# A change to a kernel

A Trainium2 kernel in Tile. Each change is traced through the code before it is run; then its result is given, and at the end why.

## The inputs

From the reference program:

~~~python
D_MODEL = 1024
BATCH = 1
SEQ = 512
DEPTH = 1
DEC_BATCH = 8
DEC_SEQ = 4
PAST_LEN = 256
PAGE_SIZE = 128
D_CONV = 512
CONV_WIDTH = 3
N_HEADS = 8
HEAD_DIM = 64
D_ATTN = N_HEADS * HEAD_DIM
Q_BLOCK = 128
N_GROUPS = 4
EXPERTS_PER_GROUP = 4
N_EXPERTS = N_GROUPS * EXPERTS_PER_GROUP
TOP_K = 2
D_EXPERT = 512
LN_EPS = 1e-5
DEEPNORM_ALPHA = (2 * DEPTH) ** 0.25
DEEPNORM_BETA = (8 * DEPTH) ** -0.25
N_IN = 3 * D_CONV + 3 * D_ATTN + N_HEADS + 2 * D_MODEL
SPLIT_POINTS = (D_CONV, 2 * D_CONV, 3 * D_CONV,
                3 * D_CONV + D_ATTN, 3 * D_CONV + 2 * D_ATTN, 3 * D_CONV + 3 * D_ATTN,
                3 * D_CONV + 3 * D_ATTN + N_HEADS, 3 * D_CONV + 3 * D_ATTN + N_HEADS + D_MODEL)
kernel_name = 'hybrid_conv_fox_hmoe_decode_step'
_drawn_inputs = setup_inputs
def setup_inputs(seed: int = 0) -> dict:
    key = jax.random.key(seed)
    ks = jax.random.split(key, 24)
    n_pages = PAST_LEN // PAGE_SIZE
    n_used = DEC_BATCH * n_pages
    n_pool = n_used + (n_used + 3) // 4
    f32 = jnp.float32
    nrm = lambda k, shape, s: jax.random.normal(k, shape, f32) * s
    page_table = jax.random.permutation(ks[0], n_pool)[:n_used].reshape(DEC_BATCH, n_pages).astype(jnp.int32)
    return {
        'x_prompt': nrm(ks[1], (BATCH, SEQ, D_MODEL), 1.0),
        'x_sample': nrm(ks[2], (DEC_BATCH, DEC_SEQ, D_MODEL), 1.0),
        'cache_k': nrm(ks[3], (DEPTH, n_pool, PAGE_SIZE, N_HEADS, HEAD_DIM), 1.0),
        'cache_v': nrm(ks[4], (DEPTH, n_pool, PAGE_SIZE, N_HEADS, HEAD_DIM), 1.0),
        'cache_logf': jax.nn.log_sigmoid(3.0 + nrm(ks[5], (DEPTH, n_pool, PAGE_SIZE, N_HEADS), 1.0)),
        'state_conv': nrm(ks[6], (DEPTH, DEC_BATCH, CONV_WIDTH - 1, D_CONV), 0.5),
        'page_table': page_table,
        'w_in': nrm(ks[7], (DEPTH, D_MODEL, N_IN), D_MODEL ** -0.5),
        'b_f': 3.0 + nrm(ks[8], (DEPTH, N_HEADS), 0.5),
        'conv_w': nrm(ks[9], (DEPTH, CONV_WIDTH, D_CONV), 0.5),
        'w_conv_out': nrm(ks[10], (DEPTH, D_CONV, D_MODEL), D_CONV ** -0.5),
        'w_attn_out': nrm(ks[11], (DEPTH, D_ATTN, D_MODEL), D_ATTN ** -0.5),
        'w_o': nrm(ks[12], (DEPTH, D_MODEL, D_MODEL), DEEPNORM_BETA * D_MODEL ** -0.5),
        'ln1_g': 1.0 + nrm(ks[13], (DEPTH, D_MODEL), 0.05),
        'ln1_b': nrm(ks[14], (DEPTH, D_MODEL), 0.02),
        'w_group': nrm(ks[15], (DEPTH, D_MODEL, N_GROUPS), D_MODEL ** -0.5),
        'w_router': nrm(ks[16], (DEPTH, D_MODEL, N_EXPERTS), D_MODEL ** -0.5),
        'w1': nrm(ks[17], (DEPTH, N_EXPERTS, D_MODEL, D_EXPERT), D_MODEL ** -0.5),
        'w3': nrm(ks[18], (DEPTH, N_EXPERTS, D_MODEL, D_EXPERT), D_MODEL ** -0.5),
        'w2': nrm(ks[19], (DEPTH, N_EXPERTS, D_EXPERT, D_MODEL), DEEPNORM_BETA * D_EXPERT ** -0.5),
        'ln2_g': 1.0 + nrm(ks[20], (DEPTH, D_MODEL), 0.05),
        'ln2_b': nrm(ks[21], (DEPTH, D_MODEL), 0.02),
    }
def setup_inputs(seed=0):
    import zlib
    import numpy as np
    out = dict(_drawn_inputs(seed))
    spreads = {}
    factors = {'cache_logf': 4.753, 'ln2_b': 2.755}
    for name, (base, spread) in spreads.items():
        noise = np.random.default_rng([zlib.crc32(name.encode()), seed]).standard_normal(out[name].shape)
        drawn = base * np.exp(spread * noise) if base else spread * noise
        out[name] = __import__('jax').numpy.asarray(drawn.astype(out[name].dtype))
    for name, factor in factors.items():
        out[name] = (out[name] * factor).astype(out[name].dtype)
    return out
~~~

## The kernel

This version passes the check below. Parts that the changes do not touch are left out, as marked.

~~~python
from contextlib import ExitStack
import concourse.bass as bass
import concourse.tile as tile
from concourse import mybir
from concourse._compat import with_exitstack
from concourse.masks import make_identity
import concourse._compat as _compat
def _quiet(msg, *args, **kwargs):
    kwargs.pop("level", None)
_compat.warn_once_per_call_stack = _quiet
_compat.log.warn_once_per_call_stack = _quiet
F32 = mybir.dt.float32
F32R = mybir.dt.float32r
BF = mybir.dt.bfloat16
F16 = mybir.dt.float16
I32 = mybir.dt.int32
AF = mybir.ActivationFunctionType
ALU = mybir.AluOpType
AX = mybir.AxisListType.X
PSUM = bass.MemoryType.PSUM
D = 1024
NPR = 512
NSM = 32
T = NPR + NSM
HT = T // 2
NT = 5
NH = 8
HD = 64
PG = 128
NE = 16
NG = 4
EG = 4
NR = NG + NE
DE = 512
EPS = 1e-5
ALPHA = 2.0 ** 0.25
CAP = 96
BIG = 1.0e30
FAR = 1024.0
NRB = 2
NPRE = 6
UN0 = 2
SB = 3
NE0 = 2
TAIL = """add01 mean0- square0- add11 mean1- square1- add20 add21 mean2- square2- inverse0- factor0p norm_pool0-
# ... lines 46 to 48 left out
WB = 4
KC = 2
ORDER = (4, 0, 1, 2, 3)
RING = ["pre"] * NPRE + ["rawb"] * NRB + ["raw"] * 2 + ["half"] * 6
LAG = 2
MID = 4
FIRST = (1, 2, 3, 0, 4)
WARM = 8
HOLDO = 1
WS = 1
XF = 3
QK0 = 5
QK1 = 4
WX = 1
WU = 1
XW = 3
CW = 3
X1Q = "gggaa"
ACQ = "gggaa"
# ... lines 68 to 70 left out
PM = 2
ZPE = (3, 4)
AHEAD = 5
THR0 = 16
YB = 2
NXG = 3
VW = 260
LATE = (15, 16, 17)
ACTU = (13, 14)
C_XC, C_BG, C_CG, C_Q, C_K, C_V, C_FG, C_GA, C_GB = 0, 512, 1024, 1536, 2048, 2560, 3072, 3080, 4104
@with_exitstack
def layer_kernel(ctx: ExitStack, tc: tile.TileContext, i_, o_):
    nc = tc.nc
    mm = nc.tensor.matmul
    x_p = i_["x_prompt"].rearrange("a s d -> (a s) d")
    x_s = i_["x_sample"].rearrange("a s d -> (a s) d")
    ck_rows = i_["cache_k"].rearrange("l n p h d -> (l n p) (h d)")
    cv_rows = i_["cache_v"].rearrange("l n p h d -> (l n p) (h d)")
    cf_rows = i_["cache_logf"].rearrange("l n p h -> (l n) (p h)")
    n_rows = ck_rows.shape[0]
    n_pool = cf_rows.shape[0]
    st_rows = i_["state_conv"].rearrange("l n r c -> (l n r) c")
    ptab = i_["page_table"]
# ... lines 94 to 112 left out
    def rows_of(t):
        return 128 if t < 4 else NSM
    x1d = tc.dram_tile([T, D], F32, name="x1d")
    acc = tc.dram_tile([T, D], F32, name="acc")
    cdr = tc.dram_tile([NH, NPR], F32, name="cdr")
    const = ctx.enter_context(tc.tile_pool(name="const", bufs=1))
    base_p = ctx.enter_context(tc.tile_pool(name="basep", bufs=1))
    psum = ctx.enter_context(tc.tile_pool(name="psum", bufs=1, space=PSUM))
    ph1 = ExitStack()
    p1 = ph1.enter_context(tc.tile_pool(name="p1", bufs=1))
    pha = ExitStack()
    pa = pha.enter_context(tc.tile_pool(name="pa", bufs=1, side="right"))
    def half(name, shape, dt=F32):
        return base_p.tile(shape, dt, name=name, tag="half", bufs=6)
    def halves_of(name, shape, dt=F32):
        return [half(f"{name}{a}", shape, dt) for a in range(2)]
    def ps_mm(name):
        return psum.tile([128, 2, 512], F32, name=name, tag="mm", bufs=2)
    def ps_s(name):
        return psum.tile([128, 512], F32, name=name, tag="s", bufs=2)
    def ps_t(name):
        return psum.tile([128, 4, 128], F32, name=name, tag="t", bufs=1)
    def ps_o(name):
        return psum.tile([128, 4, 128], F32, name=name, tag="o", bufs=1)
    def split(src, shape, name, eng=None):
        h = base_p.tile(shape, F32R, name=name + "h", tag="wh", bufs=WB)
        l = base_p.tile(shape, F32R, name=name + "l", tag="wl", bufs=WB)
        nc.scalar.activation(h, src, AF.Copy)
        (eng or nc.vector).tensor_sub(l, src, h.bitcast(F32))
        return h, l
    def mm3(out, ah, al, bh, bl, first, last):
        mm(out, al, bh, start=first, stop=False)
        mm(out, ah, bl, start=False, stop=False)
        return mm(out, ah, bh, start=False, stop=last)
    onesb = const.tile([128, 128], BF, name="onesb")
# ... lines 148 to 151 left out
    ident = const.tile([128, 128], F32, name="ident")
    make_identity(nc, ident)
    def f8(name, dt=F32, shape=None):
        return p1.tile(shape or [128, 4, T], dt, name=name, tag="f8", bufs=5)
    def raw_tile(name, w=256):
        return base_p.tile([128, 8, w], F32, name=name, tag="raw", bufs=2)
    def raw_in(c0, name, w=256):
        r = raw_tile(name, w)
        raw_ins.append(nc.sync.dma_start(r, w_in[:, :, c0:c0 + w]))
        return r
    raw_ins = []
    xa = [f8(f"xa{a}", shape=[128, 2, D]) for a in range(3)]
    def x_in(t):
        n = rows_of(t)
        nc.sync.dma_start(xa[t // 2][:n, t % 2], x_p[t * 128:(t + 1) * 128, :] if t < 4 else x_s)
    x_in(0)
    rv = [raw_tile("wv0", VW)]
    for a in range(2):
        nc.sync.dma_start(rv[0][:, 4 * a:4 * a + 4], w_in[:, 4 * a:4 * a + 4, C_V:C_V + VW])
    x_in(1)
    x_in(2)
    x_in(3)
    x_in(4)
    rv.append(raw_in(C_V + VW, "wv1", VW))
    bfb = pa.tile([128, NH], F32, name="bfb")
    nc.gpsimd.dma_start(bfb, i_["b_f"].to_broadcast([128, NH]))
    cw = p1.tile([128, 3, 4], F32, name="cw")
    nc.gpsimd.dma_start(cw, i_["conv_w"].rearrange("l j (f p) -> p (l j) f", p=128),
                        allow_slow_non_contiguous=True)
    st_sb = p1.tile([16, 512], F32, name="st_sb", tag="stsb")
    nc.gpsimd.dma_start(st_sb, st_rows)
    ptb = pa.tile([128, 16], I32, name="ptb")
    nc.gpsimd.dma_start(ptb, ptab.rearrange("n j -> (n j)").unsqueeze(0).to_broadcast([128, 16]))
    pt16 = pa.tile([16, 1], I32, name="pt16")
    for j in range(2):
        nc.gpsimd.dma_start(pt16[8 * j:8 * j + 8, :], ptab[:, j:j + 1])
    wrr = const.tile([128, 8, NR], F32, name="wrr")
    nc.gpsimd.dma_start(wrr[:, :, :NG], w_g)
    nc.gpsimd.dma_start(wrr[:, :, NG:], w_r)
    gb = const.tile([128, 2, 8], F32, name="gb")
    for a, nm_ in enumerate(("ln1_g", "ln1_b")):
        nc.gpsimd.dma_start(gb[:, a], i_[nm_].rearrange("l (k p) -> p (l k)", p=128),
                            allow_slow_non_contiguous=True)
    xth = halves_of("xth", [128, 4, T], F32R)
    xtl = halves_of("xtl", [128, 4, T], F32R)
    def x_feat(t):
        n = rows_of(t)
        cs = slice(t * 128, t * 128 + n)
        pm = ps_mm("xT").rearrange("p a (k c) -> p (a k) c", k=4)
        for k in range(8):
            nc.tensor.transpose(pm[:, k, :n], xa[t // 2][:n, t % 2, k * 128:(k + 1) * 128], ident[:n, :n])
        kk = (slice(0, 4), slice(4, 8))
        done = [nc.scalar.activation(xth[a][:, :, cs], pm[:, kk[a], :n], AF.Copy) for a in range(2)]
        done += [nc.vector.tensor_sub(xtl[a][:, :, cs], pm[:, kk[a], :n], xth[a][:, :, cs].bitcast(F32))
                 for a in range(2)]
        if t == NT - 1:
            nc.vector.tensor_copy(smp, pm[:, :, :n])
        return done
    smp = pa.tile([128, 8, NSM], F32, name="smp")
    sel = const.tile([128, NSM], F32, name="sel")
    halves = [(0, slice(0, HT)), (1, slice(HT, T))]
    def sample_rows(name, smp, w_of, n, part):
        pm = ps_mm(name)
        for i in range(2):
            for c in range(4):
                k = 2 * c + i
                mm(pm[32 * c:32 * c + 32, 0, :n], smp[:, k], w_of(k), start=i == 0, stop=i == 1,
                   skip_group_check=True)
        nc.scalar.activation(part[:, :n], pm[:, 0, :n], AF.Copy)
        mm(pm[:NSM, 1, :n], sel, part[:, :n], start=True, stop=True)
        return pm[:NSM, 1, :n]
    v = pa.tile([128, NT, 512], F32, name="v")
    zf = pa.tile([128, NT, NH], F32, name="zf")
    nc.gpsimd.memset(zf[:, 4], 0.0)
    xs = [x_feat(0)]
    x0 = xs[0]
    nc.vector.tensor_reduce(sel, ident.rearrange("p (c j) -> p j c", c=4), axis=AX, op=ALU.add)
    for un in range(2):
        hl = []
        for a in (0, 3, 6):
            with ExitStack() as st:
                if un or a:
                    for i in x0[1::2]:
                        st.enter_context(tc.issue_after(i.ins))
                hl.append(split(rv[un][:, a:min(a + 3, 8)], [128, min(3, 8 - a), VW], "wv"))
        def w_of(k):
            return hl[k // 3][0][:, k % 3], hl[k // 3][1][:, k % 3]
        for t in (range(NT) if un == 0 else (4, 0, 1, 2, 3)):
            n = rows_of(t)
            if un == 0 and t + 1 < NT and t:
                xs.append(x_feat(t + 1))
                x0 = xs[min(t + 1, XW)]
            if t < 4:
                pm = ps_mm("pv")
                ts = slice(t * 128, t * 128 + n)
                for k in range(8):
                    if (un, t, k) == (0, 0, XF):
                        xs.append(x_feat(1))
                        x0 = xs[min(1, XW)]
                    mm3(pm[:n, 0, :VW], xth[k // 4][:, k % 4, ts], xtl[k // 4][:, k % 4, ts], *w_of(k), k == 0, k == 7)
                pv = pm[:n, 0, :VW]
            else:
                part = pa.tile([128, VW], F32, name="vpart", tag="at_t", bufs=2)
                pv = sample_rows("pvs", smp, lambda k: rv[un][:, k], VW, part)
            if un == 0:
                nc.scalar.activation(v[:n, t, :VW], pv, AF.Copy)
            else:
                nc.scalar.activation(v[:n, t, VW:], pv[:, :512 - VW], AF.Copy)
                nc.vector.tensor_add(zf[:n, t], pv[:, 512 - VW:], bfb[:n])
    nc.gpsimd.dma_start(vp_o.rearrange("(t p) c -> p t c", p=128), v[:, :4])
    nc.gpsimd.dma_start(vs_o, v[:NSM, 4])
    zz = zf.rearrange("p t h -> p (t h)")
    lft = pa.tile([128, NT, NH], F32, name="lft")
    def fs(name):
        return pa.tile([128, NT * NH], F32, name=name)
    az, ez, u, lu = fs("az"), fs("ez"), fs("uz"), fs("lu")
    nc.scalar.activation(az, zz, AF.Abs)
    nc.scalar.activation(ez, az, AF.Exp, scale=-1.0)
    nc.vector.tensor_scalar(u, ez, 1.0, None, op0=ALU.add)
    ln_done = nc.scalar.activation(lu, u, AF.Ln)
    wtab = const.tile([128, 1], F32, name="wtab")
    if WX:
        with tc.issue_after(ln_done.ins):
            nc.scalar.activation(wtab, az[:, 0:1], AF.Exp, scale=0.0)
    nc.vector.tensor_scalar(lu, lu, 1e-30, None, op0=ALU.add)
    nc.vector.tensor_scalar(u, u, 1.0, 1e-30, op0=ALU.subtract, op1=ALU.add)
    nc.vector.reciprocal(u, u)
    nc.vector.tensor_mul(lu, lu, u)
    nc.vector.tensor_mul(lu, lu, ez)
    nc.vector.scalar_tensor_tensor(lft.rearrange("p t h -> p (t h)"), zz, 0.0, lu, op0=ALU.min, op1=ALU.subtract)
    nc.gpsimd.dma_start(fp_o.rearrange("(t p) h -> p t h", p=128), lft[:, :4])
    nc.gpsimd.dma_start(fs_o, lft[:NSM, 4])
    held = ExitStack()
    held.enter_context(tc.issue_after(xs[CW][-1].ins))
    identb = const.tile([128, 128], BF, name="identb")
    nc.vector.tensor_copy(identb, ident)
    ones = pa.tile([128, 288], F32, name="ones")
    nc.gpsimd.memset(ones, 1.0)
    upto = pa.tile([128, 128], F32, name="upto")
    nc.gpsimd.affine_select(upto, ones[:, :128], pattern=[[1, 128]], compare_op=ALU.is_ge, fill=0.0,
                            base=0, channel_multiplier=-1)
    upto4 = pa.tile([NSM, NSM], F32, name="upto4")
# ... lines 294 to 296 left out
    cmask = pa.tile([128, 128], BF, name="cmask")
# ... lines 298 to 300 left out
    later = pa.tile([128, 128], F32, name="later")
    nc.gpsimd.affine_select(later, ones[:, :128], pattern=[[-1, 128]], compare_op=ALU.is_gt, fill=0.0,
                            base=0, channel_multiplier=1)
    before = const.tile([128, 128], BF, name="before")
    nc.gpsimd.affine_select(before, ones[:, :128], pattern=[[1, 128]], compare_op=ALU.is_gt, fill=0.0,
                            base=0, channel_multiplier=-1)
    rsel = pa.tile([NH, 4, NH, 4], F32, name="rsel")
# ... lines 308 to 310 left out
    prow = const.tile([128, 1], I32, name="prow")
    nc.gpsimd.iota(prow, pattern=[[0, 1]], base=0, channel_multiplier=1)
    pcol = const.tile([128, 1], F32, name="pcol")
    nc.vector.tensor_copy(pcol, prow)
    slot = const.tile([128, CAP], BF, name="slot")
    nc.gpsimd.iota(slot, pattern=[[1, CAP]], base=1, channel_multiplier=0,
                   allow_small_or_imprecise_dtypes=True)
    rn = pa.tile([128, 2], F32, name="rn")
    rni = pa.tile([128, 2], I32, name="rni")
# ... lines 320 to 322 left out
    coln = p1.tile([128, 2, 8, 4], F32, name="coln", tag="trc", bufs=2)
# ... lines 324 to 327 left out
    smask = pa.tile([128, 2, 32], BF, name="smask")
    for g in range(2):
        a = p1.tile([128, 32], F32, name="sma", tag="tra", bufs=2)
        b = p1.tile([128, 32], F32, name="smb", tag="trb", bufs=2)
        nc.vector.tensor_scalar(a, coln[:, 0].rearrange("p a b -> p (a b)"), -4.0 * g, rn[:, 0:1],
                                op0=ALU.add, op1=ALU.is_equal)
        nc.vector.tensor_scalar(b, coln[:, 1].rearrange("p a b -> p (a b)"), rn[:, 1:2], None,
                                op0=ALU.is_le)
        nc.vector.tensor_mul(a, a, b)
        nc.vector.tensor_scalar(smask[:, g], a, 1.0, BIG, op0=ALU.subtract, op1=ALU.mult)
    pgi = pa.tile([128, 16], I32, name="pgi")
# ... lines 339 to 341 left out
    def page(rows, x, slot_):
        nc.gpsimd.indirect_dma_start(out=pages[slot_ // 4][:, slot_ % 4], out_offset=None, in_=rows,
                                     in_offset=bass.IndirectOffsetOnAxis(ap=pgi[:, x:x + 1], axis=0))
    for x in range(8):
        page(ck_rows, x, x)
    def proj_steps(wh, wl, box, name="pj"):
        pm = ps_mm(name)
        for hf, cs in halves:
            for k in range(8):
                mm3(pm[:, hf, :HT], wh[:, k], wl[:, k], xth[k // 4][:, k % 4, cs], xtl[k // 4][:, k % 4, cs], k == 0, k == 7)
                if k == 3:
                    yield
            if hf == 0:
                yield
        box.append(pm[:, :, :HT])
    def proj(wh, wl):
        box = []
        for _ in proj_steps(wh, wl, box):
            pass
        return box[0]
    def h2(ap):
        return ap.rearrange("p (a b) -> p a b", a=2)
    def cols(raw, c, name):
        return split(raw[:, :, c * 128:(c + 1) * 128], [128, 8, 128], name)
    qT, kT = f8("qT"), f8("kT")
    def qk_steps(un):
        raws = [raw_in(c0 + 256 * un, "wqk") for c0 in (C_Q, C_K)]
        for c in range(2):
            for dst, raw, sc in ((qT, raws[0], HD ** -0.5), (kT, raws[1], 1.0)):
                box = []
                yield from proj_steps(*cols(raw, c, "wqk"), box)
                nc.scalar.activation(h2(dst[:, 2 * un + c]), box[0], AF.Copy, scale=sc)
                yield
    stT = p1.tile([128, 4, 16], F32, name="stT")
    ych, ycl = f8("ych", F32R), f8("ycl", F32R)
    ctl = p1.tile([128, 4, 2 + 16], F32, name="ctl")
    def conv_steps():
        for un in range(2):
# ... lines 380 to 383 left out
            for c in range(2):
# ... lines 385 to 387 left out
                cg = p1.tile([128, T], F32, name="cg", tag="tra", bufs=2)
# ... lines 389 to 393 left out
                U = p1.tile([128, 2 + NPR + 48], F32, name="U", tag="trb", bufs=2)
# ... lines 395 to 401 left out
                V = p1.tile([128, T], F32, name="V", tag="trc", bufs=2)
# ... lines 403 to 415 left out
            for c in range(2):
# ... lines 417 to 419 left out
                V = vs[c]
# ... lines 421 to 424 left out
    def run(gen, n=10 ** 9):
        for _ in range(n):
            if next(gen, run) is run:
                return
# ... lines 429 to 437 left out
    cq = pa.tile([128, 4, NH], F32, name="cq")
    nc.vector.tensor_copy(cq.rearrange("p t h -> p (t h)"), cpv[:, :32])
    esb = pa.tile([NH, NSM], F32, name="esb")
# ... lines 441 to 444 left out
    nege = pa.tile([NH, NSM], F32, name="nege")
# ... lines 446 to 454 left out
    cc = p1.tile([NH, NPR], F32, name="cc", tag="stsb")
# ... lines 456 to 458 left out
    def later_steps():
        yield from qk_steps(1)
        yield from conv_steps()
    rest = later_steps()
    OT = f8("OT")
    ckbs = {}
    qks = {}
    def scores(pr, i):
        if i == 0:
            ckbs[pr] = pa.tile([128, 2, NPR], F32, name="ckb", tag="ckb", bufs=2)
            for hh in range(2):
                nc.gpsimd.dma_start(ckbs[pr][:, hh], cdr[2 * pr + hh:2 * pr + hh + 1, :].to_broadcast([128, NPR]))
        if i == 1:
            h_ = base_p.tile([128, 2, NPR], F32R, name="qkh", tag="wh", bufs=WB)
            l_ = base_p.tile([128, 2, NPR], F32R, name="qkl", tag="wl", bufs=WB)
# ... lines 474 to 478 left out
        nm = pa.tile([128, 3, 2], F32, name="nm", tag="nm", bufs=4)
        out = []
        for hh in range(2):
            rs = slice(64 * hh, 64 * hh + 64)
            S = ps_s("S")
# ... lines 484 to 493 left out
            tt = pa.tile([128, 512], F32, name="at_t", tag="at_t", bufs=2)
# ... lines 495 to 497 left out
            pp = pa.tile([128, 512], F32, name="at_p", tag="at_p", bufs=4)
# ... lines 499 to 505 left out
    def weights_t(i, pp):
        ptp = ps_mm("ptp")
        for hh in range(2):
            for j in range(i + 1):
                nc.tensor.transpose(ptp[:, hh, j * 128:(j + 1) * 128], pp[hh][:, j * 128:(j + 1) * 128], ident)
        pt = pa.tile([128, 2, 512], F32, name="at_pt", tag="at_pt", bufs=2)
        n = 128 * (i + 1)
        nc.scalar.activation(pt[:, :, :n], ptp[:, :, :n], AF.Copy)
        return pt
    def values(pr, i, pt):
        po = (ps_t if i % 2 else ps_o)("po")[:, 0]
        for j in range(i + 1):
            for hh in range(2):
                h = 2 * pr + hh
                mm(po[64 * hh:64 * hh + 64], v[:, j, h * HD:(h + 1) * HD], pt[:, hh, j * 128:(j + 1) * 128],
                   start=j == 0, stop=j == i, skip_group_check=True)
        nc.scalar.activation(OT[:, pr, i * 128:(i + 1) * 128], po, AF.Copy)
    jobs = [(pr, i) for pr in range(4) for i in range(4)]
    pp = scores(*jobs[0])
    for x, (pr, i) in enumerate(jobs):
        if x == 13:
            lg = pa.tile([16, PG, NH], F32, name="lg", tag="ckb", bufs=2)
# ... lines 528 to 539 left out
    lt = pa.tile([128, 16, NH], F32, name="lt", tag="lt")
# ... lines 541 to 547 left out
    dd = pa.tile([128, 2, 64], F32, name="dd", tag="dd")
    nc.vector.tensor_copy(dd, dps[:, 0].rearrange("p (a b) -> p a b", a=2))
    for g in range(2):
        tg = NPR + 16 * g
        qbd = pa.tile([128, 4, 4, 32], F32, name="qbd", tag="at_t", bufs=2)
        nc.gpsimd.memset(qbd, 0.0)
        for pr in range(4):
            for hh in range(2):
                rs = slice(64 * hh, 64 * hh + 64)
                c0 = (2 * pr + hh) * 4
                nc.vector.tensor_copy(qbd[rs, pr, :, c0:c0 + 4],
                                      qT[rs, pr, tg:tg + 16].rearrange("p (n q) -> p n q", q=4))
        eqr = pa.tile([NH, 4, NH, 4], F32, name="eqr", tag="eqr")
# ... lines 561 to 564 left out
        dde = pa.tile([128, 2, 32, 4], F32, name="dde", tag="dde")
# ... lines 566 to 568 left out
        S = ps_s("Ss")
# ... lines 570 to 574 left out
        for j in range(2):
            mm(S[:, j * 128:(j + 1) * 128], dde[:, j].rearrange("p a b -> p (a b)"), ident, start=j == 0, stop=False,
               skip_group_check=True)
        for x in range(8):
            n, j = x // 2, x % 2
            kps = (ps_t if x % 2 else ps_o)("kps")
            for pr in range(4):
                nc.tensor.transpose(kps[:, pr], pages[x // 4][:, x % 4, pr * 128:(pr + 1) * 128], ident)
            page(cv_rows, 8 * g + x, x)
            kt = pa.tile([128, 4, 128], F32, name="kt", tag="at_pt", bufs=2)
            nc.scalar.activation(kt, kps, AF.Copy)
            run(rest, 1)
            for pr in range(4):
# ... lines 588 to 590 left out
        nm = pa.tile([128, 3], F32, name="nms", tag="nm", bufs=4)
        nc.vector.tensor_reduce(nm[:, 0:1], S[:, :288], axis=AX, op=ALU.max, negate=True)
        pp = pa.tile([128, 288], F32, name="sp", tag="at_t", bufs=2)
        nc.scalar.activation(pp, S[:, :288], AF.Exp, bias=nm[:, 0:1], accum_out=nm[:, 1:2])
        nc.vector.reciprocal(nm[:, 2:3], nm[:, 1:2])
        if WS and g == 1:
            nc.scalar.activation(wtab, nm[:, 1:2], AF.Sigmoid, scale=0.0)
        run(rest, 2)
        ptp = ps_t("sptp")
        for j in range(2):
            nc.tensor.transpose(ptp[:, j], pp[:, j * 128:(j + 1) * 128], ident)
        nc.tensor.transpose(ptp[:NSM, 2], pp[:, 256:288], ident)
        pt = pa.tile([128, 3, 128], F32, name="spt", tag="at_pt", bufs=2)
        nc.vector.tensor_copy(pt[:, :2], ptp[:, :2])
        nc.vector.tensor_copy(pt[:NSM, 2], ptp[:NSM, 2])
        run(rest, 1)
        po = ps_o("spo").rearrange("p a b -> p (a b)")
        for j in range(2):
            for n in range(4):
# ... lines 610 to 615 left out
        so = pa.tile([128, 512], F32, name="so", tag="at_p", bufs=4)
        nc.vector.tensor_scalar(so, po, nm[:, 2:3], None, op0=ALU.mult)
        run(rest, 1)
        sot = ps_t("sot")
        for pr in range(4):
            nc.tensor.transpose(sot[:, pr], so[:, pr * 128:(pr + 1) * 128], ident)
        sov = sot.rearrange("p a (n h q) -> p a n h q", n=4, h=NH)
        ov = OT[:, :, tg:tg + 16].rearrange("p a (n q) -> p a n q", q=4)
        for pr in range(4):
            for hh in range(2):
                rs = slice(64 * hh, 64 * hh + 64)
                nc.vector.tensor_copy(ov[rs, pr], sov[rs, pr, :, 2 * pr + hh])
        if g == 0:
            run(rest, 6)
    for t in range(NT):
        n = rows_of(t)
        kps = (ps_t if t % 2 else ps_o)("kout")
        for pr in range(4):
            nc.tensor.transpose(kps[:n, pr], kT[:, pr, t * 128:t * 128 + n], ident)
        ko = pa.tile([128, 4, 128], F32, name="ko", tag="at_pt", bufs=2)
        ko_last = nc.scalar.activation(ko[:n], kps[:n], AF.Copy)
        dst = kp_o[t * 128:(t + 1) * 128, :] if t < 4 else ks_o
        nc.gpsimd.dma_start(dst, ko[:n].rearrange("p a b -> p (a b)"))
        run(rest, 1)
    run(rest)
    cps = ps_t("cps")
    for f in range(4):
        nc.tensor.transpose(cps[:2, f], ctl[:, f, 0:2], ident)
    cpo = p1.tile([2, 512], F32, name="cpo", tag="tra", bufs=2)
    nc.vector.tensor_copy(cpo, cps[:2].rearrange("p a b -> p (a b)"))
    nc.gpsimd.dma_start(cp_o, cpo)
    cps = ps_o("cps2")
    for f in range(4):
        nc.tensor.transpose(cps[:16, f], ctl[:, f, 2:], ident)
    cso = p1.tile([16, 512], F32, name="cso", tag="tra", bufs=2)
    cso_last = nc.vector.tensor_copy(cso, cps[:16].rearrange("p a b -> p (a b)"))
    nc.gpsimd.dma_start(cs_o, cso)
    def raw_4k(src, name, tag="raw"):
        r = base_p.tile([128, 4, 512], F32, name=name, tag=tag, bufs=2)
        nc.sync.dma_start(r, src)
        return r
    pha.close()
    pr_p = ctx.enter_context(tc.tile_pool(name="prp", bufs=1, side="right"))
    loads = []
    ring = {"n": 0, "p": 0, "e": []}
    ring_order = RING
    def raw_e(src, name):
        if ring["e"]:
            return ring["e"].pop(0)
        return raw_load(src, name)
    def raw_load(src, name):
        kind = ring_order[ring["n"] % len(ring_order)]
# ... lines 668 to 670 left out
        elif kind == "pre":
            r = pr_p.tile([128, 4, 512], F32, name=name, tag="pre", bufs=NPRE)
        elif kind == "raw":
            r = base_p.tile([128, 4, 512], F32, name=name, tag="raw", bufs=2)
        else:
            r = p2.tile([128, 4, 512], F32, name=name, tag="rawb", bufs=NRB)
        if ring["n"] in LATE:
            with tc.issue_after(first.ins):
                ld = nc.gpsimd.dma_start(r, src)
        elif ring["n"] in ACTU:
            with tc.issue_after(last_x1.ins):
                ld = nc.sync.dma_start(r, src)
        else:
            with ExitStack() as st:
                if ring["n"] > NPRE:
                    st.enter_context(tc.issue_after(x_load.ins))
                ld = nc.sync.dma_start(r, src)
        loads.append(ld)
        if ring["n"] > THR0:
            tc.add_manual_dep(ld.ins, loads[-1 - AHEAD].ins.name,
# ... lines 691 to 695 left out
    def branch(w_out, c_gate, sh, sl, first):
        late = []
        def output(f, e, wh, wl, c):
            m = mix[f // 4][:, f % 4]
            py = ps_mm("py")
            for hf, cs in halves:
                for k in range(4):
                    mm3(py[:, hf, :HT], wh[:, k, c * 128:(c + 1) * 128], wl[:, k, c * 128:(c + 1) * 128],
                        sh[:, k, cs], sl[:, k, cs], k == 0, k == 3)
            if first:
                nc.vector.tensor_mul(h2(m), h2(e), py[:, :, :HT])
            else:
                nc.vector.tensor_mul(h2(e), h2(e), py[:, :, :HT])
                nc.vector.tensor_add(m, m, e)
        for un in range(4):
            if un % 2 == 0:
                ro = raw_4k(w_out[:, :, un * 256:un * 256 + 512], "wob")
            rg = raw_in(c_gate + 256 * un, "wga")
            if len(ring["e"]) < NPRE and (un >= UN0 or not first):
                with tc.issue_after(raw_ins[-1].ins):
                    ring["e"].append(raw_load(units[len(ring["e"])], "we"))
            for c in range(2):
# ... lines 718 to 720 left out
                e = p1.tile([128, T], F32, name="sg", tag=("tra", "trb", "trc")[f % 3], bufs=2)
# ... lines 722 to 748 left out
    p2 = ctx.enter_context(tc.tile_pool(name="p2", bufs=1))
    msm = p2.tile([128, 8, NSM], F32, name="msm", tag="soh", bufs=2)
# ... lines 751 to 754 left out
    for b in range(NXG):
        xgs.append(p2.tile([128, D], F32, name=f"xg{b}"))
# ... lines 757 to 762 left out
    def lnw(i, w):
        for a, nm_ in enumerate((f"ln{i}_g", f"ln{i}_b")):
            nc.sync.dma_start(w[a], i_[nm_].to_broadcast([128, D]))
        return w
    wr3 = p2.tile([128, 2, 8, 32], F32, name="wr3", tag="xgh", bufs=1)
# ... lines 768 to 772 left out
    def small(name, shape, dt=F32):
        return p2.tile([128] + shape, dt, name=name)
    def bc(ap, k):
        return ap.unsqueeze(len(ap.shape)).to_broadcast(list(ap.shape) + [k])
# ... lines 777 to 788 left out
    stt = p2.tile([128, NT, 2, 6], F32, name="stt")
    mvs = p2.tile([128, NT, 5], F32, name="mvs")
    def ln_stats(z, n, t, a):
        nc.vector.bn_stats(stt[:n, t, a], z[:n, a * 512:(a + 1) * 512])
    def ln_scale(n, t):
        m = mvs[:n, t]
        nc.vector.bn_aggr(m[:, 0:2], stt[:n, t])
        i = nc.vector.tensor_scalar(m[:, 2:3], m[:, 1:2], EPS, None, op0=ALU.add)
        nc.scalar.activation(m[:, 2:3], m[:, 2:3], AF.Sqrt)
        nc.vector.reciprocal(m[:, 3:4], m[:, 2:3])
        return m, i
    warm = p2.tile([128, 1], F32, name="warm")
    nc.vector.memset(warm, 1.0)
    def warm_sqrt():
        nc.scalar.activation(warm, warm, AF.Sqrt)
# ... lines 804 to 808 left out
    lpart = p2.tile([128, NT, 128], F32, name="lpart", tag="xgl", bufs=1)
# ... lines 810 to 813 left out
    def parts_of(x, n, cm=None):
# ... lines 815 to 819 left out
        zT = p2.tile([128, 4, 128], F32, name="zT", tag=("hh", "hl")[x % 2], bufs=1)
# ... lines 821 to 833 left out
        dv = p2.tile([128, 5, 4, 4], F32, name="dv", tag="dv", bufs=2)
# ... lines 835 to 848 left out
    def ln1_out(x):
# ... lines 850 to 852 left out
        x1 = p2.tile([128, D], F32, name="x1", tag="y", bufs=YB)
# ... lines 854 to 879 left out
    for n in range(2):
        cs = slice(n * 512, (n + 1) * 512)
        hl = []
# ... lines 883 to 886 left out
        for x in (FIRST if n == 0 else range(NT)):
            t = order[x]
            if (n, x) == (0, 3):
                ones2 = p2.tile([128, 128], F32, name="ones2", tag="soh", bufs=2)
                nc.gpsimd.memset(ones2, 1.0)
                wsum = p2.tile([128, 2, 32], F32, name="wsum", tag="dv", bufs=2)
# ... lines 893 to 906 left out
            else:
                part = p2.tile([128, 512], F32, name="opart", tag="su", bufs=1)
# ... lines 909 to 911 left out
            if n == 1:
                sc, agg_last = ln_scale(m, t)
                cm = p2.tile([128, NR], F32, name="cm", tag="cm", bufs=2)
# ... lines 915 to 921 left out
                def both(x=x, cm=cm):
                    parts_of(x, 1, cm)
                    if x < NT - 1:
                        ln1_out(x)
# ... lines 926 to 937 left out
    def onehots(e):
        oh = p2.tile([128, NT, CAP], BF, name="soh", tag="soh", bufs=2)
        nc.vector.tensor_tensor(oh, slot.unsqueeze(1).to_broadcast([128, NT, CAP]), bc(pos[:, :, e], CAP),
                                op=ALU.is_equal)
        onehot[e] = oh
        return oh
    def to_index(e, me):
        return nc.vector.tensor_scalar(gix[:CAP, e:e + 1], me, FAR, None, op0=ALU.add)
    def place(e):
        pmt = ps_s("pmt")
        oh = onehots(e)
        for x in range(NT):
            mm(pmt[:CAP, :5], oh[:, x], mv[:, x, e], start=x == 0, stop=x == NT - 1)
        me = p2.tile([CAP, 1], F32, name="me", tag="me", bufs=2)
        nc.vector.tensor_reduce(me, pmt[:CAP, 0:2], axis=AX, op=ALU.add)
        to_index(e, me)
        nc.vector.tensor_reduce(gat[:CAP, e:e + 1], pmt[:CAP, 2:5], axis=AX, op=ALU.add)
    def gather(e):
        return nc.gpsimd.indirect_dma_start(out=xgs[e % NXG][:CAP], out_offset=None, in_=x1d,
                                     in_offset=bass.IndirectOffsetOnAxis(ap=gix[:CAP, e:e + 1], axis=0),
                                     bounds_check=T - 1, oob_is_err=False)
    def place_early(e):
        oh = onehots(e)
        pm0 = ps_s("pm0")
        for x in range(NT):
            mm(pm0[:CAP, :1], oh[:, x], tokh[:, x:x + 1], start=x == 0, stop=x == NT - 1)
        return to_index(e, pm0[:CAP, :1]), gather(e)
    def gates_early(e):
        oh = onehot[e]
        pg0 = ps_s("pg0")
        for x in range(NT):
            mm(pg0[:CAP, :3], oh[:, x], mv[:, x, e, 2:5], start=x == 0, stop=x == NT - 1)
        nc.vector.tensor_reduce(gat[:CAP, e:e + 1], pg0[:CAP, :3], axis=AX, op=ALU.add)
# ... lines 971 to 981 left out
    pick = p2.tile([128, NT, NE], F32, name="pick", tag="dv", bufs=2)
    m1, m2, gm = small("m1", [NT]), small("m2", [NT]), small("gm", [NT])
    nc.vector.tensor_mul(pick, oh1, el)
    nc.vector.tensor_reduce(m1, pick, axis=AX, op=ALU.add)
    nc.vector.tensor_mul(pick, oh2, el)
    nc.vector.tensor_reduce(m2, pick, axis=AX, op=ALU.add)
    ge = small("ge", [NT, 4])
    nc.vector.tensor_mul(ge, goh, gl)
    nc.vector.tensor_reduce(gm, ge, axis=AX, op=ALU.add)
# ... lines 991 to 993 left out
    nc.vector.tensor_reduce(pg, ge, axis=AX, op=ALU.add)
# ... lines 995 to 1008 left out
    gr = p2.tile([128, NT, NE], F32, name="gr", tag="dv", bufs=2)
# ... lines 1010 to 1023 left out
    nc.vector.tensor_reduce(pmax, pos.rearrange(flat), axis=AX, op=ALU.max)
# ... lines 1025 to 1030 left out
    def pieces(raw, name):
        out = []
        for b in range(2):
            ring["p"] += 1
            pool = ring["p"] <= PE0 or (ring["p"] > P0 and ring["p"] % PM == 0)
            with ExitStack() as st:
                if not pool and ring["p"] <= 8:
                    st.enter_context(tc.issue_after(gix0.ins))
                out.append(split(raw[:, 2 * b:2 * b + 2], [128, 2, 512], name, nc.gpsimd if pool else None))
        return out
    def x_t(e):
        xh = p2.tile([128, 8, CAP], F32R, name="xgh", tag="xgh", bufs=1)
        xl = p2.tile([128, 8, CAP], F32R, name="xgl", tag="xgl", bufs=1)
        for q in range(2):
            pp = (ps_t if q == 0 else ps_o)("xgT")
            for k in range(4):
                nc.tensor.transpose(pp[:, k, :CAP], xgs[e % NXG].rearrange("c (p k) -> c k p", k=8)[:CAP, 4 * q + k],
                                    ident[:CAP, :CAP])
            sl = slice(4 * q, 4 * q + 4)
            nc.scalar.activation(xh[:, sl], pp[:, :, :CAP], AF.Copy)
            nc.vector.tensor_sub(xl[:, sl], pp[:, :, :CAP], xh[:, sl].bitcast(F32))
        return xh, xl
    def up(e, i, pab, xh, xl):
        for a in range(2):
            raw = raw_e((w1, w3)[i][:, e, 4 * a:4 * a + 4], "we")
            hl = pieces(raw, "we")
            for kk in range(4):
                k = 4 * a + kk
                wh, wl = hl[kk // 2]
                mm3(pab[:CAP, i], xh[:, k], xl[:, k], wh[:, kk % 2], wl[:, kk % 2], k == 0, k == 7)
    def glu(pab):
        su = p2.tile([CAP, 512], F32, name="su", tag="su", bufs=1)
        nc.scalar.activation(su, pab[:CAP, 0], AF.Silu)
        nc.vector.tensor_mul(su, su, pab[:CAP, 1])
        return su
    def h_t(su, tag=None):
# ... lines 1067 to 1069 left out
        if tag:
            both = p2.tile([128, 8, CAP], F32R, name="hhl", tag=tag, bufs=1)
            hh, hl_ = both[:, :4], both[:, 4:]
        else:
            hh = p2.tile([128, 4, CAP], F32R, name="hh", tag="hh", bufs=1)
            hl_ = p2.tile([128, 4, CAP], F32R, name="hl", tag="hl", bufs=1)
# ... lines 1076 to 1080 left out
    def down_pieces(e, n):
        return pieces(raw_e(w2[:, e, :, n * 512:(n + 1) * 512], "wd"), "wd")
    def down_mm(py, hl, hh, hl_, ks=range(4)):
        for k in ks:
            wh, wl = hl[k // 2]
            pe_last.append(mm3(py[:CAP], hh[:, k], hl_[:, k], wh[:, k % 2], wl[:, k % 2], k == 0, k == 3))
    def down_half(e, n, hh, hl_):
        hl = down_pieces(e, n)
        py = ps_s("py")
        down_mm(py, hl, hh, hl_)
        return py[:CAP]
    def down(e, hh, hl_):
        y = p2.tile([CAP, D], F32, name="y", tag="y", bufs=YB)
        for n in range(2):
            py = down_half(e, n, hh, hl_)
            nc.scalar.activation(y[:, n * 512:(n + 1) * 512], py, AF.Copy, scale=gat[:CAP, e:e + 1])
        nc.gpsimd.indirect_dma_start(out=acc, out_offset=bass.IndirectOffsetOnAxis(ap=gix[:CAP, e:e + 1], axis=0),
                                     in_=y, in_offset=None, bounds_check=T - 1, oob_is_err=False,
                                     compute_op=ALU.add)
    E0 = NE - KC
    yhl, ohT = {}, {}
    def onehots_t(e):
        if not ohT:
            ohT["all"] = pr_p.tile([CAP, KC, NT, 128], F32R, name="ohT", tag="pre", bufs=NPRE)
        ohp = psum.tile([CAP, NT, 128], BF, name="ohp", tag="o", bufs=1)
        for x in range(NT):
            nc.tensor.transpose(ohp[:, x], onehot[e][:, x], identb)
        ohT[e] = ohT["all"][:, e - E0]
        nc.vector.tensor_copy(ohT[e], ohp)
    def keep_half(e, n, py):
        cs = slice(n * 512, (n + 1) * 512)
        yh, yl = yhl[e][:, 0, cs], yhl[e][:, 1, cs]
        return (nc.scalar.activation(yh, py, AF.Copy, scale=gat[:CAP, e:e + 1]),
                nc.vector.scalar_tensor_tensor(yl, py, gat[:CAP, e:e + 1], yh.bitcast(F32), op0=ALU.mult,
                                               op1=ALU.subtract))
    def down_kept(e, hh, hl_):
        yhl[e] = p2.tile([CAP, 2, D], F32R, name="yhl", tag="rawb", bufs=NRB)
        for n in range(2):
            keep_half(e, n, down_half(e, n, hh, hl_))
# ... lines 1120 to 1157 left out
    def z_load(x):
        t = order[x]
        if x % 2 == 0:
            zt.append(pr_p.tile([128, 2, D], F32, name="z", tag="pre", bufs=NPRE))
        m = rows_of(t)
        z = zt[-1][:m, x % 2]
        nc.sync.dma_start(z, acc[t * 128:t * 128 + m, :])
    def z_part(x, e, ns=(0, 1)):
        m = rows_of(order[x])
        for n in ns:
            cs = slice(n * 512, (n + 1) * 512)
            mm(pz[x][n][:m], ohT[e][:, x, :m], yhl[e][:, 1, cs], start=e == E0, stop=False)
            pe_last.append(mm(pz[x][n][:m], ohT[e][:, x, :m], yhl[e][:, 0, cs], start=False,
                              stop=e == NE - 1 and x not in ZPE))
    pz = {}
    def z_bank(x):
        if x == 2:
            pz[x] = [(ps_t, ps_o)[n]("pz2").rearrange("p a b -> p (a b)") for n in range(2)]
        elif x == SB:
            pz[x] = [ps_s("pz3") for n in range(2)]
        else:
            p = ps_mm("pz")
            pz[x] = [p[:, n] for n in range(2)]
        for e in range(E0, NE - 1):
            z_part(x, e)
# ... lines 1183 to 1186 left out
    lw = pr_p.tile([128, 2, D], F32, name="lnw", tag="pre", bufs=NPRE)
    ln_g, ln_b = lnw(2, [lw[:, a] for a in range(2)])
    nc.scalar.activation(warm[:CAP], su[:, 0:1], AF.Sqrt, scale=0.0)
    junk = p2.tile([128, D], F32, name="junk", tag="y", bufs=YB)
    ws = [p2.tile([128, 8], F32, name=f"ws{t}") for t in range(NT)]
    eps2 = p2.tile([128, 1], F32, name="eps2")
    nc.gpsimd.memset(eps2, EPS / ALPHA ** 2)
    class Rows:
        def __init__(self, t, z, keep=lambda i: i):
            m = rows_of(t)
            self.t, self.m, self.z, self.keep = t, m, z[:m], keep
            self.s, self.nm, self.q, self.r, self.v, self.f, self.s2, self.nf = (ws[t][:m, a:a + 1] for a in range(8))
        def half(self, n):
            return self.z[:, n * 512:(n + 1) * 512]
        def add(self, n, pz):
            self.keep(nc.vector.scalar_tensor_tensor(self.half(n), self.half(n), 1.0, pz[n][:self.m], op0=ALU.mult,
                                                     op1=ALU.add, accum_out=(self.s, self.s2)[n]))
        def copy(self, n, pz):
            self.keep(nc.scalar.activation(self.half(n), pz[n][:self.m], AF.Copy, accum_out=(self.s, self.s2)[n]))
        def mean(self):
            self.keep(nc.vector.tensor_scalar(self.nm, self.s, self.s2, -1.0 / D, op0=ALU.add, op1=ALU.mult))
        def square(self):
            self.keep(nc.scalar.activation(junk[:self.m], self.z, AF.Square, bias=self.nm, accum_out=self.q))
            self.keep(nc.scalar.activation(self.r, self.q, AF.Sqrt, bias=eps2[:self.m], scale=1.0 / D))
        def inverse(self):
            self.keep(nc.vector.reciprocal(self.r, self.r))
        def factor(self, eng):
            k = self.keep
            k(eng.tensor_scalar(self.v, self.q, 1.0 / D, EPS / ALPHA ** 2, op0=ALU.mult, op1=ALU.add))
            if eng is nc.vector:
                self.inverse()
            if eng is nc.vector:
                k(eng.scalar_tensor_tensor(self.f, self.v, self.r, self.r, op0=ALU.mult, op1=ALU.mult))
            else:
                k(eng.tensor_mul(self.f, self.v, self.r))
                k(eng.tensor_mul(self.f, self.f, self.r))
            k(eng.tensor_scalar(self.f, self.f, -0.5, 1.5, op0=ALU.mult, op1=ALU.add))
            k(eng.tensor_mul(self.f, self.f, self.r))
        def gain(self):
            self.keep(nc.vector.scalar_tensor_tensor(self.z, self.z, self.nm, ln_g[:self.m], op0=ALU.add,
                                                     op1=ALU.mult))
        def offset(self):
            self.keep(nc.vector.scalar_tensor_tensor(self.z, self.z, self.f, ln_b[:self.m], op0=ALU.mult,
                                                     op1=ALU.add))
        def offset_half(self, n):
            self.keep(nc.vector.scalar_tensor_tensor(self.half(n), self.half(n), self.f,
                                                     ln_b[:self.m, n * 512:(n + 1) * 512], op0=ALU.mult, op1=ALU.add))
            dst = y_p[self.t * 128:(self.t + 1) * 128, n * 512:(n + 1) * 512]
            self.keep((nc.sync, nc.scalar)[n].dma_start(dst, self.half(n)))
        def scale(self):
            self.keep(nc.scalar.activation(self.z, self.z, AF.Copy, scale=self.f))
        def offset_pool(self):
            self.keep(nc.gpsimd.tensor_add(self.z, self.z, ln_b[:self.m]))
        def norm_pool(self):
            self.keep(nc.gpsimd.tensor_mul(self.nf, self.nm, self.f))
            self.keep(nc.gpsimd.tensor_scalar(self.z, self.z, self.f, self.nf, op0=ALU.mult, op1=ALU.add))
        def gain_pool(self):
            self.keep(nc.gpsimd.tensor_mul(self.z, self.z, ln_g[:self.m]))
        def out(self, eng=nc.sync):
            self.keep(eng.dma_start(y_p[self.t * 128:(self.t + 1) * 128, :] if self.t < 4 else y_s, self.z))
    rows = [Rows(t, zt[x // 2][:, x % 2], tc.keep_in_program_order) for x, t in enumerate(order)]
    e = NE - 1
    yhl[e] = p2.tile([CAP, 2, D], F32R, name="yhl", tag="rawb", bufs=NRB)
    py = ps_s("py")
    down_mm(py, down_pieces(e, 0), *ht2)
    keep_half(e, 0, py[:CAP])
    py = ps_s("py")
# ... lines 1254 to 1256 left out
        hl = down_pieces(e, 1)
# ... lines 1258 to 1289 left out
    with tc.If(top > CAP):
        for e in range(E0, NE):
            yo = p2.tile([CAP, D], F32, name="yo", tag="xgl", bufs=1)
# ... lines 1293 to 1303 left out
        with tc.For_i(0, NE, 1) as e:
            gov = p2.tile([128, NT], F32, name="gov")
# ... lines 1306 to 1313 left out
            for n in range(2):
                wt = base_p.tile([128, 1, 4, 512], F32, name="wt2", tag="raw", bufs=2)
                nc.sync.dma_start(wt, w2[:, bass.ds(e, 1), :, n * 512:(n + 1) * 512])
                wdn.append(wt)
            for t in range(NT):
                m = rows_of(t)
                xt = p2.tile([128, D], F32, name="xt", tag="xgl", bufs=1)
                nc.sync.dma_start(xt[:m], x1d[t * 128:t * 128 + m, :])
                xT = p2.tile([128, 8, 128], F32, name="xoT", tag="xgh", bufs=1)
# ... lines 1323 to 1332 left out
                su = p2.tile([128, 512], F32, name="suo", tag="su", bufs=1)
# ... lines 1334 to 1338 left out
                hT = p2.tile([128, 4, 128], F32, name="hoT", tag="hh", bufs=1)
# ... lines 1340 to 1357 left out
_INS = ['x_prompt', 'x_sample', 'cache_k', 'cache_v', 'cache_logf', 'state_conv', 'page_table',
        'w_in', 'b_f', 'conv_w', 'w_conv_out', 'w_attn_out', 'w_o', 'ln1_g', 'ln1_b',
        'w_group', 'w_router', 'w1', 'w3', 'w2', 'ln2_g', 'ln2_b']
_OUTS = [((1, 512, 1024), 'float32'), ((8, 4, 1024), 'float32'),
# ... lines 1362 to 1364 left out
def kernel(**inputs):
# ... lines 1366 to 1371 left out
    arrays, ins, outs = {}, {}, []
    for name in _INS:
        a = _np.ascontiguousarray(inputs[name])
        arrays[f"in_{name}_dram"] = a
        ins[name] = nc.dram_tensor(f"in_{name}_dram", a.shape, _mybir.dt.from_np(a.dtype), kind="ExternalInput").ap()
    for i, (shape, dtype) in enumerate(_OUTS):
        dt = _mybir.dt.from_np(_np.dtype(dtype))
        outs.append(nc.dram_tensor(f"out_{i}_dram", shape, dt, kind="ExternalOutput").ap())
# ... lines 1380 to 1384 left out
~~~

## The check

Each version is built for the chip and then run in the instruction-level simulator with its race detector on. The run must end, and the outputs must be finite and agree with the reference within bounds. A version can fail by a data race, a semaphore race, a deadlock, NaN or inf, wrong values, a read of memory that it has not written, or a refusal by the build. The simulator fills memory that was never written with NaN and refuses most reads of bytes that still belong to an earlier tile. Tile gives a tile its slot at its first write; tiles of one tag take their slots in the order in which the code first writes them, while other ready work may be reordered; a deadlock over slots is found when the kernel is built.

## Change 1, to the kernel above

~~~diff
--- before.py
+++ after.py
@@ -56,7 +56,8 @@
 WARM = 8
 HOLDO = 1
 WS = 1
-XF = 3
+XF = 2
+RV = (0,)
 QK0 = 5
 QK1 = 4
 WX = 1
@@ -134,10 +135,13 @@
         return psum.tile([128, 4, 128], F32, name=name, tag="t", bufs=1)
     def ps_o(name):
         return psum.tile([128, 4, 128], F32, name=name, tag="o", bufs=1)
-    def split(src, shape, name, eng=None):
+    def split(src, shape, name, eng=None, rnd=None):
         h = base_p.tile(shape, F32R, name=name + "h", tag="wh", bufs=WB)
         l = base_p.tile(shape, F32R, name=name + "l", tag="wl", bufs=WB)
-        nc.scalar.activation(h, src, AF.Copy)
+        if rnd:
+            rnd.tensor_copy(h, src)
+        else:
+            nc.scalar.activation(h, src, AF.Copy)
         (eng or nc.vector).tensor_sub(l, src, h.bitcast(F32))
         return h, l
     def mm3(out, ah, al, bh, bl, first, last):
@@ -197,15 +201,15 @@
     def x_feat(t):
         n = rows_of(t)
         cs = slice(t * 128, t * 128 + n)
-        pm = ps_mm("xT").rearrange("p a (k c) -> p (a k) c", k=4)
+        pm = [ps_t("xT"), ps_o("xT")]
         for k in range(8):
-            nc.tensor.transpose(pm[:, k, :n], xa[t // 2][:n, t % 2, k * 128:(k + 1) * 128], ident[:n, :n])
-        kk = (slice(0, 4), slice(4, 8))
-        done = [nc.scalar.activation(xth[a][:, :, cs], pm[:, kk[a], :n], AF.Copy) for a in range(2)]
-        done += [nc.vector.tensor_sub(xtl[a][:, :, cs], pm[:, kk[a], :n], xth[a][:, :, cs].bitcast(F32))
+            nc.tensor.transpose(pm[k // 4][:, k % 4, :n], xa[t // 2][:n, t % 2, k * 128:(k + 1) * 128], ident[:n, :n])
+        done = [nc.scalar.activation(xth[a][:, :, cs], pm[a][:, :, :n], AF.Copy) for a in range(2)]
+        done += [nc.vector.tensor_sub(xtl[a][:, :, cs], pm[a][:, :, :n], xth[a][:, :, cs].bitcast(F32))
                  for a in range(2)]
         if t == NT - 1:
-            nc.vector.tensor_copy(smp, pm[:, :, :n])
+            for a in range(2):
+                nc.vector.tensor_copy(smp[:, 4 * a:4 * a + 4], pm[a][:, :, :n])
         return done
     smp = pa.tile([128, 8, NSM], F32, name="smp")
     sel = const.tile([128, NSM], F32, name="sel")
@@ -225,7 +229,6 @@
     nc.gpsimd.memset(zf[:, 4], 0.0)
     xs = [x_feat(0)]
     x0 = xs[0]
-    nc.vector.tensor_reduce(sel, ident.rearrange("p (c j) -> p j c", c=4), axis=AX, op=ALU.add)
     for un in range(2):
         hl = []
         for a in (0, 3, 6):
@@ -233,7 +236,8 @@
                 if un or a:
                     for i in x0[1::2]:
                         st.enter_context(tc.issue_after(i.ins))
-                hl.append(split(rv[un][:, a:min(a + 3, 8)], [128, min(3, 8 - a), VW], "wv"))
+                hl.append(split(rv[un][:, a:min(a + 3, 8)], [128, min(3, 8 - a), VW], "wv",
+                                rnd=nc.vector if un == 0 and a in RV else None))
         def w_of(k):
             return hl[k // 3][0][:, k % 3], hl[k // 3][1][:, k % 3]
         for t in (range(NT) if un == 0 else (4, 0, 1, 2, 3)):
@@ -285,6 +289,7 @@
     held.enter_context(tc.issue_after(xs[CW][-1].ins))
     identb = const.tile([128, 128], BF, name="identb")
     nc.vector.tensor_copy(identb, ident)
+    nc.vector.tensor_reduce(sel, ident.rearrange("p (c j) -> p j c", c=4), axis=AX, op=ALU.add)
     ones = pa.tile([128, 288], F32, name="ones")
     nc.gpsimd.memset(ones, 1.0)
     upto = pa.tile([128, 128], F32, name="upto")
~~~

### Trace

1. The diff, hunk by hunk.
 - Constants: `XF` goes from 3 to 2, and a new `RV = (0,)`.
 - `split`: a new parameter `rnd`, which moves the rounding write of `h` (tag `wh`) from ScalarE to `rnd.tensor_copy`.
 - `x_feat`: the transposes leave `ps_mm` (tag `mm`, two banks, bufs 2) for `ps_t` and `ps_o` (tags `t` and `o`, one bank each, bufs 1). `smp` is filled by two copies.
 - The line `nc.vector.tensor_reduce(sel, ...)` before the `un` loop is removed.
 - The split call passes `rnd=nc.vector` for un = 0, a = 0.
 - The same `tensor_reduce` into `sel` is added after `nc.vector.tensor_copy(identb, ident)`.

2. `XF`. The line is `if (un, t, k) == (0, 0, XF): xs.append(x_feat(1))`. It now fires at k = 2 of t = 0 rather than k = 3. `xs` still grows as x_feat(0), x_feat(1), then x_feat(2) at t = 1, x_feat(3) at t = 2 and x_feat(4) at t = 3. At t = 0 the guard `and t` is false, so x_feat(1) is not made twice. `xs[CW]` with CW = 3 is x_feat(3). By the end of the loop there are five entries, so the index holds. In the middle of the pv group of t = 0, TensorE switches to transposes into other banks. The `pv` group lies in its own `mm` tile, and the `first_mm` zero region is only the bank being written (the Trainium skill, PSUM page), so the transposes do not clear the bits of `pv`.

3. `split` with `rnd`. Is a VectorE write of an F32R tile legal? The neighbouring line `(eng or nc.vector).tensor_sub(l, src, h.bitcast(F32))` already writes an F32R tile from VectorE, with an SBUF source and an SBUF destination. `tensor_copy(h, src)` takes `rv[0][:, 0:3]`, of shape [128, 3, 260], into `h` of shape [128, 3, 260], so the shapes agree. The subtraction then reads `h` on the same engine. That is a same-engine read after write, and the dependency is traced by Tile, which emits the wait. `h` holds the rounded value provided the copy into F32R rounds on write. If it did not, h would equal src and l would be zero, and the result would be a precision question about TensorE's reading of `h`. The Trainium skill does not say. Nothing printed makes it a definite fault.

4. Order on tags `wh` and `wl`. For a = 0 the writes come in program order: h(0), l(0), then h(3), l(3), and h(6), l(6). With WB = 4 slots per tag, three are used in un = 0, and the fourth by the first split of un = 1. The next one waits for the readers of the first tile, the last of which are the pv matmuls of un = 0, all earlier in program order. No cycle appears. The `issue_after` block opens only when `un or a`, so the a = 0 VectorE copy is not tied to any `x0` instruction.

5. `x_feat`. `pm = [ps_t("xT"), ps_o("xT")]`, each [128, 4, 128] fp32 = 2048 bytes, exactly one bank. Trip k = 0 writes `pm[0][:, 0, :n]`, k = 3 writes `pm[0][:, 3, :n]`, k = 4 writes `pm[1][:, 0, :n]`, and k = 7 writes `pm[1][:, 3, :n]`. Readers are `xth[a][:, :, cs]` from `pm[a][:, :, :n]`, both [128, 4, n], which matches features 4a to 4a+3 as before, when `kk[a]` picked 0-3 and 4-7. For t = 4, n = 32 and `ident[:32, :32]`. `smp[:, 4 * a:4 * a + 4]` covers 0-3 and 4-7, so all eight rows are filled from the right halves.

6. Can the single slot of tags `t` and `o` deadlock? x_feat(t+1) needs x_feat(t)'s two ScalarE reads and two VectorE subtractions to finish. Those depend only on the transposes of x_feat(t) and, for the subtractions, also on its two ScalarE copies. The a = 3 and a = 6 splits wait on `x0[1::2]`, that is `done[1]` (ScalarE) and `done[3]` (VectorE), which are still the same positions in the four-element list. Those instructions precede the splits, and do not depend on them. No backward edge is found. `mm` has less traffic than before, so its two slots are not strained.

7. `sel`. The tile is made by `sel = const.tile([128, NSM], F32, name="sel")`, which writes nothing. Who writes it, and who reads it first? The only printed write is the `tensor_reduce`, now placed after `held.enter_context(...)` and `identb`, behind the whole `for un in range(2)` loop. The read is in `sample_rows`: `mm(pm[:NSM, 1, :n], sel, part[:, :n], start=True, stop=True)`.

8. Is `sample_rows` called before the moved line? The loop has the branch `if t < 4: ... else: ... pv = sample_rows("pvs", smp, lambda k: rv[un][:, k], VW, part)`. For un = 0, t runs 0, 1, 2, 3, 4, so the fifth trip calls it. For un = 1 the order is (4, 0, 1, 2, 3), so the first trip calls it. Both calls come before the line that computes `sel`.

9. Could Tile order the later write before these reads? Tile derives dependencies from the traced order: a read traced first gives the later write a write-after-read edge, so the write must wait for the matmul. Reordering of ready work cannot turn it round. Could an unseen line fill `sel`? The region from its creation to the loop is printed in full, `x_feat`, `halves`, `sample_rows`, `v`, `zf` and `memset(zf[:, 4], 0.0)`, and none of it writes `sel`.

10. What the matmul then meets: its stationary operand [128, 32] was never written, in a tile that has not had a first write when the read is traced. The pool `const` has bufs 1 and `sel` its own tag, so no earlier copy holds the selection matrix either. The read is of memory not written, whether it is reported when the tile without a slot is read or by the simulator's fill of NaN. Were it run through, NaN would pass through `pv` into `v[:, 4]` and `zf[:, 4]`, but the read itself comes earlier.

11. Remaining place: the new position itself. `ident` is ready, and `held` is a pure ordering edge to `xs[3][-1]`, which is a VectorE subtraction. Any `sample_rows` call after this point would find `sel` filled, so only the two V calls suffer.

12. Weighing. Steps 2 to 6 close, apart from the rounding question left open in step 3. Steps 7 to 10 give a fault on every schedule: `sel` is read by two matmuls before its only write. A NaN in an output would be a later consequence, and a builder complaint about a read without a first write would be the same fault under another report. The forecast is failure by a read of unwritten memory.

Verdict before the run: it reads memory that it has not written, or goes out of bounds (chance of passing: 3 in 100).

### Result

The version read memory that it had not written, or went out of bounds.

~~~text
RuntimeError: Attempt to read data for sbuf tensor sel_126 (id: 25) accessed memory that's uninitialized
~~~

## Trying a fix

Steps 7 to 10 found this fault. The tensor `sel_126` of the message is the tile `sel` that `sample_rows` reads as stationary operand, while its `tensor_reduce` comes after the `un` loop. A repair has to write `sel` before the first call; its old line does that and leaves the rest of the change alone.

~~~diff
--- before.py
+++ after.py
@@ -230,4 +230,5 @@
     xs = [x_feat(0)]
     x0 = xs[0]
+    nc.vector.tensor_reduce(sel, ident.rearrange("p (c j) -> p j c", c=4), axis=AX, op=ALU.add)
     for un in range(2):
         hl = []
@@ -290,5 +291,4 @@
     identb = const.tile([128, 128], BF, name="identb")
     nc.vector.tensor_copy(identb, ident)
-    nc.vector.tensor_reduce(sel, ident.rearrange("p (c j) -> p j c", c=4), axis=AX, op=ALU.add)
     ones = pa.tile([128, 288], F32, name="ones")
     nc.gpsimd.memset(ones, 1.0)
~~~

With the reduction traced before the loop, both sample calls depend on a filled `sel`, and its source `ident` is already made. The slots and shapes of the new `x_feat` close by count: two one-bank tiles, four features each. What remains is the VectorE rounding of `h` into F32R, and any second fault that the first one hid, such as an order between the `t` and `o` tiles. Neither shows a definite fault, so a pass is likely. Chance of passing: 88 in 100.

The patched version passed the check.

The pass confirms that `sel` now has its write before both `sample_rows` calls, and that `XF = 2`, `rnd=nc.vector` and the `ps_t`/`ps_o` transposes pass together; none was run alone, and the patched version was not run on a chip. The patch cures the fault. It gives up the later place of the reduction. Any place in the loop traced before the call at un = 0, t = 4 would also supply the write.

## Why change 1 failed

The deciding rule comes from the message and the check: memory must be written before it is read. Tile takes its dependencies from the traced order, so a write traced after a read can only follow it.

Before the change, the reduction stood ahead of the `un` loop, and each call of `sample_rows` waited for it.

By the code, a chip would be harmed too (not run): the matmul would take whatever the SBUF held as its stationary operand and put wrong sample rows into `v[:, 4]` and `zf[:, 4]`.

The trace in hindsight. The forecast was right, by the real cause. Steps 7 to 9 decided it, and they hold. Step 3 left the VectorE rounding into F32R open; the failing run does not settle it, but the patched version keeps `RV = (0,)` and `rnd=nc.vector`, so the check accepts it there. The `ps_t`/`ps_o` transposes of steps 5 and 6 also stay in the patched version.

To carry over. When a change moves the first write of a tile to a later place, list every reader of that tile, including those inside helper functions such as `sample_rows`, and find the first call of each against the new place.
